# A change to a kernel

A Trainium2 kernel in raw Bass. Each change is traced through the code before it is run; then its result is given, and at the end why.

## The inputs

From the reference program:

~~~python
D_MODEL = 1024
BATCH = 1
SEQ = 512
DEPTH = 1
HG_HEADS = 8
HG_HEAD_DIM = 128
HG_WIDTH = HG_HEADS * HG_HEAD_DIM
HG_CHUNK = 64
LRU_WIDTH = D_MODEL
LRU_HEADS = 8
LRU_HEAD_DIM = LRU_WIDTH // LRU_HEADS
LRU_CONV = 4
LRU_C = 8.0
CONV_WIDTH = D_MODEL
CONV_KERNEL = 31
N_BRANCH = 3
D_FF = 2816
MIX_COLS = (4 * HG_WIDTH) + (2 * LRU_WIDTH) + (2 * CONV_WIDTH) + (N_BRANCH * D_MODEL)
_first_inputs = first_inputs
_narrow_inputs = first_inputs
GRID_W = 64
CTX_LEN = 256
A_HEADS = 8
A_HEAD_DIM = 64
D_A = A_HEADS * A_HEAD_DIM
LORA_W = 64
LORA_A = 64
LORA_G = 128
B_HEADS = 8
B_HEAD_DIM = 64
D_B = B_HEADS * B_HEAD_DIM
WIN_H = 8
WIN_W = 16
N_EXPERTS = 16
N_GROUPS = 4
EXPERTS_PER_GROUP = N_EXPERTS // N_GROUPS
TOP_K = 2
D_EXPERT = 512
RMS_EPS = 1e-6
GN_EPS = 64e-5
IN_SPLITS = (D_A, D_A, D_A, 2 * LORA_W, 2 * LORA_A, LORA_G, D_B, D_B, D_B, D_MODEL, D_MODEL)
IN_COLS = sum(IN_SPLITS)
IN_OFFSETS = tuple(int(o) for o in np.cumsum(IN_SPLITS)[:-1])
def setup_inputs(seed=0):
    out = dict(first_inputs(seed))
    for name, value in second_inputs(seed + 1).items():
        if name != "x":
            out[name + "_2"] = value
    return out
def setup_inputs(seed=0):
    import zlib
    import numpy as np
    out = dict(_drawn_inputs(seed))
    spreads = {}
    factors = {'cv_dw_b': 3.132,
     'cv_ln_g': 4.837,
     'cv_ln_b': 4.827,
     'ctx_2': 8.0,
     'c_ctx_2': 8.0,
     'mod_b_2': 8.0,
     'norm1_g_2': 8.0,
     'norm2_g_2': 37.686,
     'rw_w0_2': 43.512,
     'rw_w_lora_b_2': 64.0,
     'rw_a0_2': 64.0,
     'rw_a_lora_b_2': 64.0,
     'rw_k_k_2': 64.0,
     'rw_k_a_2': 64.0,
     'rw_r_k_2': 3.138,
     'rw_ln_g_2': 64.0,
     'rw_ln_b_2': 64.0,
     'na_q_g_2': 8.0,
     'na_k_g_2': 8.0,
     'na_rpb_2': 8.0,
     'proj_b_2': 7.306,
     'router_bias_2': 8.0}
    for name, (base, spread) in spreads.items():
        noise = np.random.default_rng([zlib.crc32(name.encode()), seed]).standard_normal(out[name].shape)
        drawn = base * np.exp(spread * noise) if base else spread * noise
        out[name] = jnp.asarray(drawn.astype(out[name].dtype))
    for name, factor in factors.items():
        out[name] = (out[name] * factor).astype(out[name].dtype)
    return out
~~~

## The kernel

This version passes the check below. Parts that the changes do not touch are left out, as marked.

~~~python
from contextlib import ExitStack
import numpy as np
import concourse.bass as bass
from concourse import mybir
ALU = mybir.AluOpType
ACT = mybir.ActivationFunctionType
AX = mybir.AxisListType
F32 = mybir.dt.float32
U32 = mybir.dt.uint32
F32R = mybir.dt.float32r
P = 128
T = 512
TC = 256
TA = T + TC
D = 1024
DT = D // P
FF = 2816
FT = FF // P
HEADS = 8
SLAB = 8
RING = 4
E = 16
DE = 512
# ... lines 24 to 36 left out
for _n, _c in PAR:
    PAR_AT[_n] = _at
    _at += _c
# ... lines 40 to 46 stand in the diff
    SLAB_AT[_n] = _at
    _at += _c
N_SLABS = _at
# ... lines 50 to 56 stand in the diff
    def __init__(self, sem, names, base=0):
        self.sem, self.names, self.base = sem, names.split(), base
        assert len(set(self.names)) == len(self.names)
    def at(self, unit, name):
        return unit * len(self.names) + (self.base + self.names.index(name) + 1)
    def end(self, units):
        return self.base + units * len(self.names)
class Order:
    def __init__(self, sem, marks):
        self.sem = sem
        self.value = {mark: n + 1 for n, mark in enumerate(marks)}
        assert len(self.value) == len(marks)
    def at(self, name, unit):
# ... lines 70 to 76 stand in the diff
            return ctx.enter_context(nc.sbuf_tensor(name, shape, dt))
        def sem(name):
            return ctx.enter_context(nc.semaphore(name))
# ... lines 80 to 86 left out
        resid, resid_r = both_types("resid", [P, DT, T])
        xn, xn_r = both_types("xn", [P, DT, T])
# ... lines 89 to 91 left out
        ident = sb("ident", [P, P])
        shared = sb("shared", [P, 2432])
# ... lines 94 to 101 left out
        mem = sb("mem", [P, 69 * T])
        def part_of_mem(name, first, shape, dt=F32R):
            return nc.alloc_sbuf_tensor_at(name, [P] + shape, dt, offset=mem_at + 4 * first)
        big = mem[:, 0:32 * T].rearrange("p (b a t) -> p b a t", b=4, a=DT)
        work = mem[:, 32 * T:69 * T]
        hid_hi = part_of_mem("hid_hi", 0, [FT, T])
        hid_lo = part_of_mem("hid_lo", FT * T, [FT, T])
        ffn_xh = part_of_mem("ffn_xh", 2 * FT * T, [DT, T])
# ... lines 110 to 116 stand in the diff
        def col(name, i=0, n=1):
            a = PAR_AT[name]
            return pv[:, a + i:a + i + n] if isinstance(i, int) else pv[:, bass.ds(i + a, n)]
        slab_in = [sem(f"slab_in{r}") for r in range(RING)]
        slab_used = sem("slab_used")
# ... lines 122 to 124 left out
        setup = Steps(sem("setup_act"), "e lnu el")
        setup_v = Steps(sem("setup_dve"), "m t0 smx s1 lb omlb al u c sp0 sp1 sp2 sp3 sp4")
# ... lines 127 to 132 left out
        w_hi = sem("w_hi")
        w_lo = sem("w_lo")
        x_hi = sem("x_hi")
        x_lo = sem("x_lo")
# ... lines 137 to 143 left out
        def slab(part, j, i=0, per=0):
# ... lines 145 to 147 left out
        def use_slab(pe, part, j, i=0, per=0):
# ... lines 149 to 151 left out
        def f(ap):
            return ap.bitcast(F32)
        def split_hi(act, part, j, i=0, per=0):
            w = use_slab(act, part, j, i, per)
            act.activation(WHI.get(part, whi)[:, (SLAB_AT[part] + j) % RING, :, :], w, ACT.Copy).then_inc(w_hi, 1)
        def split_lo(pool, part, j, i=0, per=0):
            s = (SLAB_AT[part] + j) % RING
            pool.wait_ge(w_hi, i * per + (SPLIT_AT[part] + j + 1))
            pool.tensor_tensor(ring_r[:, s, :, :], ring[:, s, :, :], f(WHI.get(part, whi)[:, s, :, :]), ALU.subtract).then_inc(w_lo, 1)
        def use_split(pe, part, j, i=0, per=0):
            s = (SLAB_AT[part] + j) % RING
            pe.wait_ge(w_lo, i * per + (SPLIT_AT[part] + j + 1))
            return WHI.get(part, whi)[:, s, :, :], ring_r[:, s, :, :]
        def product(pe, bank, w, b, x_hi_, x_lo_, start, stop):
            hi, lo = w
            pe.matmul(bank, lo[:, b, :], x_hi_, start=start, stop=False, skip_group_check=True)
            pe.matmul(bank, hi[:, b, :], x_hi_, start=False, stop=False, skip_group_check=True)
            return pe.matmul(bank, hi[:, b, :], x_lo_, start=False, stop=stop, skip_group_check=True)
# ... lines 170 to 292 left out
        def ffn_pe(pe, n):
            part = f"ffn{n + 1}_in"
            base = n * FT
# ... lines 296 to 306 left out
            part = f"ffn{n + 1}_out"
# ... lines 308 to 332 left out
        def ffn_act(act, n):
            base = n * FT
            part = f"ffn{n + 1}_in"
# ... lines 336 to 350 left out
        def ffn_pool(pool, n):
            part = f"ffn{n + 1}_in"
# ... lines 353 to 357 left out
        def ffn_dve(dve, n):
            base = n * FT
# ... lines 360 to 386 left out
        hv.base = len(hv.names)
# ... lines 388 to 433 left out
        def hgrn_scores(pe, h, li):
            bank = 5 + li % 2
# ... lines 436 to 638 left out
        lv.base = len(lv.names)
# ... lines 640 to 661 left out
        def lru_proj(pe, j, j0, i, gates=None):
# ... lines 663 to 793 left out
                dve.wait_ge(la.sem, la.at(j, "mult"))
# ... lines 795 to 820 left out
        def merge_pe(pe):
            for n in range(STEPS):
                b, m = divmod(n, DT)
                pair = 2 * (n % 3)
# ... lines 825 to 855 left out
        def merge_act(act):
            def next_slab(j):
                if j < 2 * STEPS:
                    split_hi(act, "merge", j)
                elif j < 2 * STEPS + 4:
                    split_hi(act, "mix_out", j - 2 * STEPS)
            def high(m):
# ... lines 863 to 884 left out
        def merge_dve(dve):
            def low(n, k, src):
# ... lines 887 to 917 left out
        N0 = 22784
        sqc = mem[:, N0:N0 + DT * TC].rearrange("p (k t) -> p k t", t=TC)
        stdc = mem[:, N0 + DT * TC:N0 + DT * TC + TC]
        yb = mem[:, N0:N0 + 4 * T].rearrange("p (k t) -> p k t", t=T)
# ... lines 922 to 928 left out
        mask_in = sem("mask_in")
# ... lines 930 to 939 left out
        v2_act = sem("v2_act")
        v2_dve = sem("v2_dve")
        spilled = sem("spilled")
        xh2 = part_of_mem("xh2", 49 * T, [DT, T])
        hch = part_of_mem("hch", 44 * T + T // 2, [DT, TC])
        hcl = part_of_mem("hcl", 20736, [DT, TC])
# ... lines 946 to 949 left out
        def mod_rows(pe, groups):
            for n in groups:
                if n >= 2:
                    pe.wait_ge(row_act, n - 1)
                for j in range(4):
# ... lines 955 to 959 left out
                    ins.then_inc(slab_used, 1)
# ... lines 961 to 977 left out
        def mod_and_norms_act(act):
            def take(groups):
                for n in groups:
                    act.wait_ge(slab_used, SLAB_AT["mod"] + 4 * n + 4)
                    act.activation(modrow[:, n * T:(n + 1) * T], psum[0:2, 2 + n % 2, :], ACT.Copy).then_inc(row_act, 1)
# ... lines 983 to 985 left out
            for j in range(DT):
                act.activation(sqc[:, j, :], hc[:, j, :], ACT.Square).then_inc(cn_act.sem, 1)
            for j in range(DT):
                act.wait_ge(xn_ready, 3 * DT + j + 1)
                act.activation(xn[:, j, :], resid[:, j, :], ACT.Square).then_inc(sq_ready, 1)
# ... lines 991 to 993 left out
            act.activation(stdc, psum[:, 5, 0:TC], ACT.Sqrt, bias=eps[:, 0:1], scale=1.0 / D).then_inc(cn_act.sem, 1)
            take(range(7, 12))
        def mod_norm_dve(dve, n, gain, shift):
            def scaled(j):
                dve.scalar_tensor_tensor(xn[:, j, :], resid[:, j, :], gain(j), std[:, :], ALU.mult, ALU.mult).then_inc(mid, 1)
            def shifted(j):
                dve.wait_ge(mid, DT * (n - 4) + j + 1)
                dve.tensor_scalar(xn[:, j, :], xn[:, j, :], shift(j), None, ALU.add).then_inc(xn_ready, 1)
# ... lines 1002 to 1010 stand in the diff
                shifted(j - 1)
                if j >= 2:
                    low(j - 2)
# ... lines 1014 to 1018 left out
        def block2_pool(pool):
            pool.wait_ge(resid_ready, 3 * DT)
            pool.dma_start(shared[:, 0:11 * P], masks).then_inc(mask_in, 16)
            pool.dma_start(hc, ctx_t).then_inc(ctx_in, 16)
            pool.wait_ge(xn_ready, 4 * DT)
            pool.dma_start(spill, resid[:, :, :]).then_inc(spilled, 16)
# ... lines 1025 to 1040 left out
        def qk_sum(pe, n):
            pe.wait_ge(qk_act.sem, qk_act.at("sq", n))
            if n == 0:
                pe.wait_ge(mask_in, 16)
# ... lines 1045 to 1051 left out
        def qk_square(act, n):
# ... lines 1053 to 1061 left out
            act.activation(qk_scratch(n), src, ACT.Square).then_inc(qk_act.sem, 1)
        def qk_root(act, n):
            act.wait_ge(qk_pe, n + 1)
            dst = qk_scratch(n)
            if n < 4:
                act.activation(dst, psum[:, 5, :], ACT.Sqrt, bias=eps[:, 3:4], scale=1.0).then_inc(qk_act.sem, 1)
            else:
                act.activation(dst[:, 0:T], psum[:, 5, :], ACT.Sqrt, bias=eps[:, 0:1], scale=1.0 / 64)
                act.activation(dst[:, T:TA], psum[:, 6, 0:TC], ACT.Sqrt, bias=eps[:, 0:1], scale=1.0 / 64).then_inc(qk_act.sem, 1)
# ... lines 1071 to 1077 left out
        def block2_pe(pe):
            for t in range(23):
                w = use_split(pe, "in2", t)
                if t >= 2:
                    pe.wait_ge(in2_act, t - 1)
# ... lines 1083 to 1089 stand in the diff
                        pe.wait_ge(x_lo, INPUT_AT["ctx"] + DT)
                    if u >= 2:
# ... lines 1092 to 1094 left out
                ins.then_inc(slab_used, 1)
# ... lines 1096 to 1098 left out
            pe.wait_ge(in2_dve, 14)
            for s in range(4):
# ... lines 1101 to 1107 stand in the diff
                        pe.matmul(psum[:, tt, :], high[:, k, at], w_low[:, cols, :], start=k == 0, stop=False, skip_group_check=True)
                        pe.matmul(psum[:, tt, :], high[:, k, at], w_high[:, cols, :], start=False, stop=False, skip_group_check=True)
                        ins = pe.matmul(psum[:, tt, :], low[:, k, at], w_high[:, cols, :], start=False, stop=k == DT - 1,
                                        skip_group_check=True)
                ins.then_inc(slab_used, 1)
# ... lines 1113 to 1116 left out
        def block2_act(act):
            split_hi(act, "in2", 0)
            split_hi(act, "in2", 1)
            for j in range(DT):
                act.wait_ge(xn_ready, 4 * DT + j + 1)
                act.activation(xh2[:, j, :], xn[:, j, :], ACT.Copy).then_inc(x_hi, 1)
            split_hi(act, "in2", 2)
            split_hi(act, "in2", 3)
            for j in range(DT):
                act.wait_ge(cn_dve, 2 + DT + j)
                act.activation(hch[:, j, :], hc[:, j, :], ACT.Copy).then_inc(x_hi, 1)
            for t in range(23):
                act.wait_ge(slab_used, SLAB_AT["in2"] + t + 1)
                act.activation(Z[:, IN2[t], 0:T], psum[:, t % 2, :], ACT.Copy).then_inc(in2_act, 1)
                if t + 4 < 23:
                    split_hi(act, "in2", t + 4)
                else:
                    split_hi(act, "v2", t + 4 - 23)
                if t < 4:
                    qk_square(act, t)
                if 1 <= t < 9:
# ... lines 1138 to 1143 stand in the diff
            na_act(act)
            rwkv_act(act)
            merge2_act(act)
            moe_act(act)
        def block2_dve(dve):
# ... lines 1149 to 1166 left out
            for j in range(DT):
                dve.wait_ge(x_hi, INPUT_AT["ctx"] + j + 1)
                dve.tensor_tensor(hcl[:, j, :], hc[:, j, :], f(hch[:, j, :]), ALU.subtract).then_inc(x_lo, 1)
            for t in range(23):
                if IN2[t] in BOTH:
                    u = t - 4
                    dve.wait_ge(slab_used, SLAB_AT["in2"] + t + 1)
                    dve.tensor_copy(Z[:, IN2[t], T:TA], psum[:, 2 + u % 2, 0:TC]).then_inc(in2_dve, 1)
                if 1 <= t < 9:
                    qk_norm(dve, t - 1)
            dve.wait_ge(slab_used, SLAB_AT["v2"] + 4)
            for tt in range(3, 6):
                dve.tensor_copy(vB[:, tt, :], psum[:, tt, :]).then_inc(v2_dve, 1)
            na_dve(dve)
# ... lines 1181 to 1196 stand in the diff
                     + [("y", 3)])
        na_d = Order(sem("na_dve"), [(m, g) for g in range(2) for m in "abmn"] + [m for g in range(UNITS) for m in
                     [("d", g), ("i", g)] + ([("o", g - 1)] if g else []) + ([(n, g + 2) for n in "abmn"] if g + 2 < UNITS else [])]
                     + [("o", UNITS - 1)])
# ... lines 1201 to 1211 stand in the diff
                    pool.dma_start(rb[p % 2][:, hh, :, :], rpb[2 * p + hh].rearrange("p (j c) -> p j c", j=16)).then_inc(rb_in, 16)
                pool.wait_ge(rb_in, p * 32 + 32)
# ... lines 1214 to 1219 stand in the diff
                r = slice(64 * hh, 64 * hh + 64)
                if g == 0:
                    pe.wait_ge(qk_dve.sem, qk_dve.end())
                    pe.wait_ge(v2_act, 3)
                    pe.wait_ge(v2_dve, 3)
                if g >= 2:
                    pe.wait_ge(na_d.sem, na_d.at("b", g - 2))
                q = Z[r, 15 + p, qt * P:(qt + 1) * P]
                pe.matmul(psum[:, g % 2, :], q, Z[r, 19 + p, 0:T], start=True, stop=True)
# ... lines 1229 to 1235 stand in the diff
                    ins = pe.transpose(psum[:, 4 + kt // 4, (kt % 4) * P:(kt % 4 + 1) * P], sc[:, g % 2, kt * P:(kt + 1) * P],
                                       ident[:, :])
                ins.then_inc(na_p.sem, 1)
            def values(g):
                pe.wait_ge(na_a.sem, na_a.at("t", g))
                pe.wait_ge(na_d.sem, na_d.at("d", g))
                if g:
                    pe.wait_ge(na_d.sem, na_d.at("o", g - 1))
                first = pair(g) * P + 64 * head(g)
                for kt in range(6):
                    ins = pe.matmul(psum[:, 6, 0:64], pT[:, g % 2, kt * P:(kt + 1) * P], vB[:, kt, first:first + 64],
                                    start=kt == 0, stop=kt == 5)
# ... lines 1248 to 1267 stand in the diff
                u = g % 8
                act.wait_ge(na_d.sem, na_d.at("n", g))
                act.activation(sc[:, g % 2, :], sc[:, g % 2, :], ACT.Exp, bias=stat[:, 1, u:u + 1],
# ... lines 1271 to 1277 stand in the diff
                act.activation(pT[:, g % 2, 0:T], psum[:, 4, :], ACT.Copy).then_inc(na_a.sem, 1)
                if g + 1 < UNITS:
# ... lines 1280 to 1285 stand in the diff
            def logits(g):
                hh, qt, u = head(g), rows(g), g % 8
# ... lines 1288 to 1290 left out
                if u == 0:
                    dve.wait_ge(rb_pool, 2 * pair(g) + 2)
                dve.tensor_tensor(sc[:, g % 2, 0:T].rearrange("p (j c) -> p j c", j=8), psum[:, g % 2, :].rearrange("p (j c) -> p j c", j=8),
                                  rb[pair(g) % 2][:, hh, 7 - 2 * qt:15 - 2 * qt, :], ALU.add).then_inc(s, 1)
                dve.tensor_copy(sc[:, g % 2, T:TA], psum[:, 2 + g % 2, 0:TC]).then_inc(s, 1)
                dve.wait_ge(s, na_d.at("b", g))
                dve.tensor_reduce(stat[:, 0, u:u + 1], sc[:, g % 2, :], AX.X, ALU.max).then_inc(s, 1)
                dve.wait_ge(s, na_d.at("m", g))
                dve.tensor_scalar(stat[:, 1, u:u + 1], stat[:, 0, u:u + 1], -1.0, None, ALU.mult).then_inc(s, 1)
            def out(g):
                hh, qt, u = head(g), rows(g), g % 8
# ... lines 1302 to 1307 stand in the diff
                u = g % 8
                dve.wait_ge(na_p.sem, na_p.at("t", g))
                dve.tensor_copy(pT[:, g % 2, T:TA], psum[:, 5, 0:TC]).then_inc(s, 1)
                dve.wait_ge(na_a.sem, na_a.at("e", g))
                dve.reciprocal(stat[:, 3, u:u + 1], stat[:, 2, u:u + 1]).then_inc(s, 1)
# ... lines 1313 to 1318 left out
        L = 64
# ... lines 1320 to 1367 left out
            def at(self, c, n):
                return self.value[c, n]
# ... lines 1370 to 1384 left out
                       + ("kt0", "kt1"))
        kn_act = Steps(sem("keynorm_act"), "s0 s1 s2 s3 l0 l1 l2 l3 r0 r1 r2 r3")
# ... lines 1387 to 1392 stand in the diff
                return (c - 4) * L if d == 0 else T - L - (c - 4) * L
            return T + c * L if d == 0 else TA - L - c * L
        def seq(base, c, d):
            o = first_token(c, d)
            src = kkn if base is None else Z[:, base:base + 4, :]
            return src[:, :, o:o + L]
        def y_chunk(c, d):
            n = c - 4 if d == 0 else 11 - c
# ... lines 1401 to 1406 stand in the diff
            pool.wait_ge(kn_dve.sem, kn_dve.end(1))
            pool.memset(st[0], 0.0).then_inc(rz, 1)
# ... lines 1409 to 1411 left out
            for c in range(NCH):
                for d in range(2):
# ... lines 1414 to 1420 left out
                    pool.tensor_tensor(half(exb, d), half(csb, d), bd(sgb[d][:, 0:4 * L]), ALU.subtract).then_inc(pool_p.sem, 1)
# ... lines 1422 to 1443 left out
        def rwkv_act(act):
            s = kn_act.sem
            act.preload_act_table_set("natural_log_exp_and_others")
            for t in range(4):
                act.wait_ge(kn_dve.sem, kn_dve.at(0, f"k{t}"))
                act.activation(knt[:, t, :], kkn[:, t, :], ACT.Square).then_inc(s, 1)
# ... lines 1450 to 1478 left out
            def unit(c):
# ... lines 1480 to 1482 left out
                act.activation(XX[c % 2].rearrange("p (n t) -> p n t", n=16), eye, ACT.Copy).then_inc(act_m.sem, 1)
            def pair_copy(c, name, dst):
                act.wait_ge(pe_m.sem, pe_m.at(c, name))
                act.activation(dst[c % 2], psum[:, M_BANK[name], :], ACT.Copy).then_inc(act_m.sem, 1)
# ... lines 1487 to 1527 left out
        def rwkv_pe(pe):
            for t in range(4):
# ... lines 1530 to 1535 stand in the diff
            pe.wait_ge(lora_in, 48)
            pe.wait_ge(rz, 3)
# ... lines 1538 to 1542 left out
            def tiles(n, bank, *terms, start=None, at=None):
                first = n * L if at is None else at
# ... lines 1545 to 1744 left out
        def rwkv_dve(dve):
# ... lines 1746 to 1762 left out
                dve.tensor_copy(wab[:, d, 4:8], col("a0", 4 * d, 4)).then_inc(s, 1)
# ... lines 1764 to 1824 left out
            def level_x(c, l):
                for d in range(2):
                    wait(pe_l, c, f"W{l}{d}")
                    wait(dve_m, c, "X") if l == 1 else wait(dve_l, c, f"x{l - 1}{d}")
                    first = 4 * L if l == 5 else 0
# ... lines 1830 to 1922 left out
        rk3 = mem[:, 15 * TA + 3200:15 * TA + 3200 + 2 * T].rearrange("p (b t) -> p b t", b=2)
        xa = Steps(sem("rwkv_out_act"), "sgl sq std g0 g1 g2 g3 " + " ".join(f"c{c}" for c in range(8)))
        xd = Steps(sem("rwkv_out_dve"), "sum mu cen var " + " ".join(f"p{q} r{q} b{q}" for q in range(4)) + " is "
# ... lines 1926 to 1931 stand in the diff
        def rwkv_out_pe(pe):
# ... lines 1933 to 1937 left out
            for q in range(4):
                pe.wait_ge(xd.sem, xd.at(0, f"r{q}"))
                pe.matmul(psum[:, 4 + q % 2, :], same_head, rk3[:, q % 2, :], start=True, stop=True).then_inc(xe.sem, 1)
            for c in range(8):
                pe.wait_ge(xd.sem, xd.at(0, f"yb{c}"))
# ... lines 1943 to 1947 left out
        def rwkv_out_act(act):
# ... lines 1949 to 1961 stand in the diff
                act.wait_ge(xe.sem, xe.at(0, f"g{q}"))
                act.activation(gat[:, q, :], psum[:, q, :], ACT.Copy).then_inc(s, 1)
            for c in range(8):
                act.wait_ge(xe.sem, xe.at(0, f"t{c}"))
# ... lines 1966 to 1972 stand in the diff
            dve.wait_ge(dve_s.sem, dve_s.end())
            dve.tensor_reduce(gst[:, 0, :], yrows, AX.X, ALU.add).then_inc(s, 1)
# ... lines 1975 to 1977 left out
            dve.tensor_tensor(yrows, yrows, gst[:, 0, :].unsqueeze(2).to_broadcast([P, 32, L]), ALU.subtract).then_inc(s, 1)
            dve.wait_ge(xa.sem, xa.at(0, "sq"))
            dve.tensor_reduce(gst[:, 1, :], ysq, AX.X, ALU.add).then_inc(s, 1)
# ... lines 1981 to 2002 left out
            for q in range(4):
                own(f"f{q}")
# ... lines 2005 to 2041 stand in the diff
            pe.wait_ge(xe.sem, xe.end(1))
# ... lines 2043 to 2062 stand in the diff
                w = use_split(pe, "out2", m)
                for k in range(DT):
                    if m == 0:
                        pe.wait_ge(x_lo, INPUT_AT["merged2"] + k + 1)
                    ins = product(pe, psum[:, m, :], w, k, m2h[:, k, :], m2l[:, k, :], k == 0, k == DT - 1)
                ins.then_inc(slab_used, 1)
                if m >= 2:
                    norm_sum(pe, 5, m - 2)
# ... lines 2071 to 2113 stand in the diff
                    low(m - 1)
            low(DT - 1)
            dve.wait_ge(reloaded, 16)
            for m in range(DT):
                dve.wait_ge(slab_used, SLAB_AT["out2"] + m + 1)
# ... lines 2119 to 2158 left out
        rs = Steps(sem("router_dve"), "lg den score sel hi lo top mid lo1 sec grp best eqg pick mxg ing pen mul msel "
# ... lines 2160 to 2368 left out
        def moe_act(act):
# ... lines 2370 to 2384 left out
            def store(b, used):
                act.wait_ge(e_used, used)
                if not is_block(b, 0):
                    act.wait_ge(y_st, b * 16)
                for n in range(2):
                    act.activation(y_t[:, n * T:(n + 1) * T], psum[:, 5 + n, :], ACT.Copy).then_inc(y_out, 1)
                act.wait_ge(y_out, b * 2 + 2)
                act.dma_start(ys_dram[bass.ds(b * P, P), :], y_t[:, :]).then_inc(y_st, 16)
# ... lines 2393 to 2418 left out
        def router_dve(dve):
# ... lines 2420 to 2433 left out
            gate = rt[9]
# ... lines 2435 to 2636 left out
def k_slabs(w):
    w = np.asarray(w)
    m = w.shape[1] // P
    return w.reshape(DT, P, m, P).transpose(2, 1, 0, 3)
def constants():
# ... lines 2642 to 2645 left out
    first = np.clip(q - 8, 0, 48)
# ... lines 2647 to 2652 left out
    return np.concatenate([m.astype(np.float32) for m in out], axis=1)
# ... lines 2654 to 2669 left out
    return np.concatenate([w, bias, order], axis=1)
def expert_slabs(i):
    first = np.stack([i["moe_w1_2"][0], i["moe_w3_2"][0]], axis=1).reshape(E, 2, 4, 2, P, DE)
    first = first.transpose(0, 1, 2, 4, 3, 5).reshape(E, 8, P, 2 * DE)
    second = i["moe_w2_2"][0].reshape(E, 4, P, D)
    return np.concatenate([first, second], axis=1).reshape(12 * E, P, D)
def lay_out(inputs):
    i = {k: np.asarray(v) for k, v in inputs.items()}
    parts = []
# ... lines 2679 to 2690 left out
    parts.append(i["mod_w_2"][0].reshape(4, 2, P, 12, T).transpose(3, 0, 2, 1, 4).reshape(48, P, SLAB, P))
    in2 = i["w_in_2"][0]
    parts.append(k_slabs(in2[:, 0:2944])[[15, 16, 17, 18, 19, 20, 21, 22, *range(4, 14), 0, 1, 2, 3, 14]])
# ... lines 2694 to 2700 stand in the diff
    two = lambda v: np.concatenate([v, v])
    table = {
# ... lines 2703 to 2729 left out
def kernel(**inputs):
    import concourse.bacc as bacc
    from concourse.bass_utils import run_bass_kernel_spmd
    arrays = {name: np.ascontiguousarray(a) for name, a in lay_out(inputs).items()}
# ... lines 2734 to 2739 stand in the diff
    hybrid_block_kernel(nc, **args)
    r = run_bass_kernel_spmd(nc, [arrays], core_ids=[0])
    got = np.asarray(r.results[0]["out"])
    return got.transpose(2, 1, 0).reshape(1, T, D)
~~~

## The check

Each version is built for the chip and then run in the instruction-level simulator with its race detector on. The run must end, and the outputs must be finite and agree with the reference within bounds. A version can fail by a data race, a semaphore race, a deadlock, NaN or inf, wrong values, a read of memory that it has not written, or a refusal by the build. The simulator fills memory that was never written with NaN and refuses most reads of bytes that still belong to an earlier tile.

## Change 1, to the kernel above

~~~diff
--- before.py
+++ after.py
@@ -40,7 +40,7 @@
 NPAR = _at
 PARTS = [("ffn1_in", 2 * FT), ("ffn1_out", FT), ("hgrn", 4 * HEADS), ("lru", 4 * DT), ("merge", 6 * DT),
          ("mix_out", DT), ("ffn2_in", 2 * FT), ("ffn2_out", FT), ("mod", 48), ("in2", 23), ("v2", 4),
-         ("merge2", 3 * DT), ("out2", DT)]
+         ("gates", 2 * DT), ("proj", DT), ("out2", DT)]
 SLAB_AT = {}
 _at = 0
 for _n, _c in PARTS:
@@ -50,7 +50,7 @@
 SPLIT_AT = {}
 _at = 0
 for _n, _c in PARTS:
-    if _n in ("ffn1_in", "ffn1_out", "ffn2_in", "ffn2_out", "merge", "mix_out", "in2", "v2", "merge2", "out2"):
+    if _n in ("ffn1_in", "ffn1_out", "ffn2_in", "ffn2_out", "merge", "mix_out", "in2", "v2", "gates", "proj", "out2"):
         SPLIT_AT[_n] = _at
         _at += _c
 class Steps:
@@ -70,7 +70,7 @@
         return self.value[name, unit]
     def end(self):
         return len(self.value)
-def hybrid_block_kernel(nc, stream, par, x_t, vbias, gate_w, masks, ctx_t, rpb, router_w, lora, experts, spill, xs_dram, ys_dram, out):
+def hybrid_block_kernel(nc, stream, par, x_t, vbias, gate_w, masks, ctx_t, rpb, router_w, lora, experts, spill, gates_dram, xs_dram, ys_dram, out):
     ctx = ExitStack()
     with ctx:
         def sb(name, shape, dt=F32):
@@ -110,7 +110,7 @@
         whi = part_of_mem("whi", 61 * T, [RING, SLAB, P])
         whi2 = part_of_mem("whi2", 57 * T, [RING, SLAB, P])
         whi3 = part_of_mem("whi3", 12 * T, [RING, SLAB, P])
-        WHI = {"in2": whi2, "v2": whi2, "merge2": whi3, "out2": whi3}
+        WHI = {"in2": whi2, "v2": whi2, "gates": whi2, "proj": whi3, "out2": whi3}
         y_hg, y_lru, y_cv, merged = (big[:, i, :, :] for i in range(4))
         gu = part_of_mem("gu", 52 * T, [2, T], F32)
         psum = ctx.enter_context(nc.psum_tensor("psum", [P, 8, T], F32))
@@ -1002,9 +1002,7 @@
             def low(j):
                 if n == 4:
                     dve.wait_ge(x_hi, INPUT_AT["in2"] + j + 1)
-                    dve.tensor_tensor(resid_r[:, j, :], xn[:, j, :], f(xh2[:, j, :]), ALU.subtract).then_inc(x_lo, 1)
-            if n == 4:
-                dve.wait_ge(spilled, 16)
+                    dve.tensor_tensor(xn_r[:, j, :], xn[:, j, :], f(xh2[:, j, :]), ALU.subtract).then_inc(x_lo, 1)
             scaled(0)
             for j in range(1, DT):
                 scaled(j)
@@ -1083,7 +1081,7 @@
                 for k in range(DT):
                     if t == 0:
                         pe.wait_ge(x_lo, INPUT_AT["in2"] + k + 1)
-                    ins = product(pe, psum[:, t % 2, :], w, k, xh2[:, k, :], resid_r[:, k, :], k == 0, k == DT - 1)
+                    ins = product(pe, psum[:, t % 2, :], w, k, xh2[:, k, :], xn_r[:, k, :], k == 0, k == DT - 1)
                 if IN2[t] in BOTH:
                     u = t - 4
                     if u == 0:
@@ -1101,7 +1099,7 @@
                 w_high, w_low = use_split(pe, "v2", s)
                 for tt in range(6):
                     at = slice(tt % 4 * P, tt % 4 * P + P)
-                    high, low = (xh2, resid_r) if tt < 4 else (hch, hcl)
+                    high, low = (xh2, xn_r) if tt < 4 else (hch, hcl)
                     for kk in range(2):
                         k = 2 * s + kk
                         cols = slice(4 * kk, 4 * kk + 4)
@@ -1138,6 +1136,8 @@
                     qk_root(act, t - 1)
                 if 4 <= t < 8:
                     qk_square(act, t)
+            for n in range(3):
+                split_hi(act, "gates", n)
             act.wait_ge(slab_used, SLAB_AT["v2"] + 4)
             for tt in range(3):
                 act.activation(vB[:, tt, :], psum[:, tt, :], ACT.Copy).then_inc(v2_act, 1)
@@ -1181,16 +1181,20 @@
             rwkv_dve(dve)
             merge2_dve(dve)
             moe_dve(dve)
-        A0 = N0 + 4 * T
-        sc = mem[:, A0:A0 + 2 * TA].rearrange("p (b k) -> p b k", b=2)
-        pT = mem[:, A0 + 2 * TA:A0 + 4 * TA].rearrange("p (b k) -> p b k", b=2)
-        osb = mem[:, A0 + 4 * TA:A0 + 4 * TA + T].rearrange("p (q c) -> p q c", q=4)
-        stat = mem[:, A0 + 4 * TA + T:A0 + 4 * TA + T + 32].rearrange("p (s u) -> p s u", s=4)
-        rb = [mem[:, at * T:(at + 4) * T].rearrange("p (h j c) -> p h j c", h=2, j=16) for at in (65, 58)]
+        att = resid[:, :, :].rearrange("p a t -> p (a t)")
+        sc = att[:, 0:2 * TA].rearrange("p (b k) -> p b k", b=2)
+        pT = att[:, 2 * TA:4 * TA].rearrange("p (b k) -> p b k", b=2)
+        osb = att[:, 4 * TA:4 * TA + T].rearrange("p (q c) -> p q c", q=4)
+        stat = att[:, 4 * TA + T:4 * TA + T + 32].rearrange("p (s u) -> p s u", s=4)
+        tanh_sb = [shared[:, 11 * P + n * T:11 * P + (n + 1) * T] for n in range(2)]
+        GATES = 2 * DT
+        gate_tanh = sem("gate_tanh")
+        gate_stored = [sem(f"gate_stored{n}") for n in range(2)]
+        rb = [mem[:, at * T:(at + 4) * T].rearrange("p (h j c) -> p h j c", h=2, j=16) for at in (65, 61)]
         UNITS = 32
         pair, head, rows = lambda g: g // 8, lambda g: g // 4 % 2, lambda g: g % 4
         na_p = Order(sem("na_pe"), [("s", 0), ("s", 1)] + [m for g in range(UNITS) for m in
-                     [("t", g)] + ([("s", g + 2)] if g + 2 < UNITS else []) + ([("y", pair(g) - 1)] if g and g % 8 == 0 else []) + [("o", g)]]
+                     [("t", g)] + ([("s", g + 2)] if g + 2 < UNITS else []) + [("o", g)] + ([("y", pair(g) - 1)] if g and g % 8 == 0 else [])]
                      + [("y", 3)])
         na_a = Order(sem("na_act"), [("e", 0)] + [m for g in range(UNITS) for m in
                      [("t", g)] + ([("e", g + 1)] if g + 1 < UNITS else []) + ([("y", pair(g) - 1)] if g and g % 8 == 0 else [])]
@@ -1201,11 +1205,7 @@
         rb_in = sem("rb_in")
         rb_pool = sem("rb_pool")
         def na_pool(pool):
-            pool.wait_ge(mask_in, 16)
-            for p in range(4):
-                if p == 1:
-                    pool.wait_ge(v2_act, 3)
-                    pool.wait_ge(v2_dve, 3)
+            def biases(p):
                 if p >= 2:
                     pool.wait_ge(na_d.sem, na_d.at("a", 8 * p - 9))
                 for hh in range(2):
@@ -1214,6 +1214,22 @@
                 for hh in range(2):
                     pool.tensor_tensor(rb[p % 2][:, hh, :, :], rb[p % 2][:, hh, :, :], window.unsqueeze(1).to_broadcast([P, 16, 64]),
                                        ALU.add).then_inc(rb_pool, 1)
+            def store(n):
+                pool.wait_ge(gate_tanh, n + 1)
+                pool.dma_start(gates_dram[:, n, :], tanh_sb[n % 2]).then_inc(gate_stored[n % 2], 16)
+            pool.wait_ge(mask_in, 16)
+            biases(0)
+            biases(1)
+            for n in range(GATES):
+                split_lo(pool, "gates", n)
+                if n >= 4:
+                    store(n - 4)
+                if n == 8:
+                    biases(2)
+                if n == 12:
+                    biases(3)
+            for n in range(GATES - 4, GATES):
+                store(n)
         def na_pe(pe):
             def scores(g):
                 p, hh, qt = pair(g), head(g), rows(g)
@@ -1229,7 +1245,9 @@
                 pe.matmul(psum[:, 2 + g % 2, 0:TC], q, Z[r, 19 + p, T:TA], start=True, stop=True).then_inc(na_p.sem, 1)
             def turned_probs(g):
                 pe.wait_ge(na_a.sem, na_a.at("e", g))
-                if g:
+                if g % 8 == 1 and g > 8:
+                    pe.wait_ge(na_a.sem, na_a.at("y", pair(g) - 1))
+                elif g:
                     pe.wait_ge(na_a.sem, na_a.at("t", g - 1))
                     pe.wait_ge(na_d.sem, na_d.at("d", g - 1))
                 for kt in range(6):
@@ -1248,20 +1266,29 @@
                 ins.then_inc(na_p.sem, 1)
             def turned_out(p):
                 pe.wait_ge(na_d.sem, na_d.at("o", 8 * p + 7))
-                if p:
-                    pe.wait_ge(na_a.sem, na_a.at("y", p - 1))
                 for qt in range(4):
-                    ins = pe.transpose(psum[:, 7, qt * P:(qt + 1) * P], osb[:, qt, :], ident[:, :])
+                    ins = pe.transpose(psum[:, 4, qt * P:(qt + 1) * P], osb[:, qt, :], ident[:, :])
                 ins.then_inc(na_p.sem, 1)
+            def gate(g, part):
+                n, first = g // 2, 4 * (g % 2) + 2 * part
+                w = use_split(pe, "gates", n)
+                if n and first == 0:
+                    pe.wait_ge(gate_tanh, n)
+                for k in (first, first + 1):
+                    ins = product(pe, psum[:, 7, :], w, k, xh2[:, k, :], xn_r[:, k, :], k == 0, k == DT - 1)
+                if first == DT - 2:
+                    ins.then_inc(slab_used, 1)
             scores(0)
             scores(1)
             for g in range(UNITS):
                 turned_probs(g)
                 if g + 2 < UNITS:
                     scores(g + 2)
+                gate(g, 0)
+                values(g)
                 if g and g % 8 == 0:
                     turned_out(pair(g) - 1)
-                values(g)
+                gate(g, 1)
             turned_out(3)
         def na_act(act):
             def probs(g):
@@ -1271,7 +1298,12 @@
                                accum_out=stat[:, 2, u:u + 1]).then_inc(na_a.sem, 1)
             def out(p):
                 act.wait_ge(na_p.sem, na_p.at("y", p))
-                act.activation(yb[:, p, :], psum[:, 7, :], ACT.Copy).then_inc(na_a.sem, 1)
+                act.activation(yb[:, p, :], psum[:, 4, :], ACT.Copy).then_inc(na_a.sem, 1)
+            def gate(n):
+                act.wait_ge(slab_used, SLAB_AT["gates"] + n + 1)
+                if n >= 2:
+                    act.wait_ge(gate_stored[n % 2], 16 * (n // 2))
+                act.activation(tanh_sb[n % 2], psum[:, 7, :], ACT.Tanh, scale=0.5).then_inc(gate_tanh, 1)
             probs(0)
             for g in range(UNITS):
                 act.wait_ge(na_p.sem, na_p.at("t", g))
@@ -1280,6 +1312,10 @@
                     probs(g + 1)
                 if g and g % 8 == 0:
                     out(pair(g) - 1)
+                if g % 2:
+                    gate(g // 2)
+                elif g // 2 + 3 < GATES:
+                    split_hi(act, "gates", g // 2 + 3)
             out(3)
         def na_dve(dve):
             s = na_d.sem
@@ -1302,6 +1338,7 @@
                 dve.wait_ge(na_p.sem, na_p.at("o", g))
                 dve.wait_ge(s, na_d.at("i", g))
                 dve.tensor_scalar(osb[:, qt, 64 * hh:64 * hh + 64], psum[:, 6, 0:64], stat[:, 3, u:u + 1], None, ALU.mult).then_inc(s, 1)
+            dve.wait_ge(spilled, 16)
             logits(0)
             logits(1)
             for g in range(UNITS):
@@ -1387,6 +1424,7 @@
         kn_dve = Steps(sem("keynorm_dve"), "k0 k1 k2 k3 m0 m1 m2 m3 n0 n1 n2 n3 f0 f1 f2 f3 w0 w1 w2 w3")
         kn_pe = sem("keynorm_pe")
         rz = sem("rwkv_zeros")
+        gates_in = [sem(f"gates_in{b}") for b in range(2)]
         lora_in = sem("lora_in")
         def first_token(c, d):
             if emits(c):
@@ -1401,6 +1439,9 @@
             return yacc[:, n, :, :]
         def rwkv_pool(pool):
             pool.wait_ge(na_a.sem, na_a.end())
+            for n in range(2):
+                pool.wait_ge(gate_stored[n], 16 * DT)
+            pool.dma_start(xn[:, :, :], gates_dram[:, 1::2, :]).then_inc(gates_in[1], 16)
             pool.dma_start(wlo[0], lora[:, 0, :]).then_inc(lora_in, 16)
             pool.dma_start(wlo[1], lora[:, 1, :]).then_inc(lora_in, 16)
             pool.dma_start(wg, lora[:, 2, :].rearrange("p (a c) -> p a c", a=2)).then_inc(lora_in, 16)
@@ -1530,6 +1571,7 @@
                 pe.wait_ge(kn_act.sem, kn_act.at(0, f"s{t}"))
                 if t == 0:
                     pe.wait_ge(na_a.sem, na_a.end())
+                    pe.wait_ge(gate_tanh, GATES)
                     pe.wait_ge(na_d.sem, na_d.end())
                 pe.matmul(psum[:, 2 * t, :], same_head, knt[:, t, 0:T], start=True, stop=True)
                 pe.matmul(psum[:, 2 * t + 1, 0:TC], same_head, knt[:, t, T:TA], start=True, stop=True).then_inc(kn_pe, 1)
@@ -1926,6 +1968,7 @@
                    + " ".join(f"ya{c} yb{c}" for c in range(8)) + " f0 f1 f2 f3")
         xe = Steps(sem("rwkv_out_pe"), "g0 g1 g2 g3 b0 b1 b2 b3 " + " ".join(f"t{c}" for c in range(8)))
         xz = sem("ybd_zero")
+        gate_a = part_of_mem("gate_a", 57 * T, [DT, T], F32)
         ye = Steps(sem("rwkv_ya"), "y")
         ysq = res_f[:, T:T + 2048].rearrange("p (n v) -> p n v", v=L)
         yrows = yacc.rearrange("p c q v -> p (c q) v")
@@ -1949,13 +1992,10 @@
             s = xa.sem
             act.wait_ge(dve_s.sem, dve_s.end())
             act.activation(sgl, Z[:, 14, 0:T], ACT.Sigmoid).then_inc(s, 1)
-            for j in range(DT):
-                act.activation(xh3[:, j, :], xn[:, j, :], ACT.Copy).then_inc(m2x_act.sem, 1)
-                if j == 3:
-                    act.wait_ge(xd.sem, xd.at(0, "cen"))
-                    act.activation(ysq, yrows, ACT.Square).then_inc(s, 1)
             for q in range(4):
                 act.activation(ybh[:, q, :], yb[:, q, :], ACT.Copy).then_inc(m2x_act.sem, 1)
+            act.wait_ge(xd.sem, xd.at(0, "cen"))
+            act.activation(ysq, yrows, ACT.Square).then_inc(s, 1)
             act.wait_ge(xd.sem, xd.at(0, "var"))
             act.activation(gst[:, 2, :], gst[:, 1, :], ACT.Sqrt, bias=eps[:, 4:5], scale=1.0 / L).then_inc(s, 1)
             for q in range(4):
@@ -1966,7 +2006,7 @@
                 act.activation(ya[:, :, c * L:(c + 1) * L], bd(psum[:, 6 + c % 2, 0:4 * L]), ACT.Copy).then_inc(s, 1)
                 if c < 4:
                     act.wait_ge(xd.sem, xd.at(0, "b3"))
-                    split_hi(act, "merge2", c)
+                    split_hi(act, "proj", c)
         def rwkv_out_dve(dve):
             s = xd.sem
             own = lambda n: dve.wait_ge(s, xd.at(0, n))
@@ -2005,37 +2045,32 @@
                 dve.scalar_tensor_tensor(ya[:, q, :], ya[:, q, :], col("ln_b", q), gat[:, q, :], ALU.add, ALU.mult).then_inc(ye.sem, 1)
         def rwkv_out_pool(pool):
             pool.wait_ge(dve_s.sem, dve_s.end())
+            pool.dma_start(gate_a[:, :, :], gates_dram[:, 0::2, :]).then_inc(gates_in[0], 16)
             for n in range(2):
                 pool.memset(ybd[n], 0.0).then_inc(xz, 1)
         merged2 = mem[:, 0:DT * T].rearrange("p (m t) -> p m t", t=T)
         gs = mem[:, DT * T:DT * T + 4 * T].rearrange("p (b s t) -> p b s t", b=2, s=2)
-        m2a = Steps(sem("merge2_act"), "ga gb")
         m2d = Steps(sem("merge2_dve"), "a b s")
-        m2a.base, m2d.base = 2 * 2, 2 * 3
         reloaded = sem("reloaded")
-        xh3 = part_of_mem("xh3", 57 * T, [DT, T])
         ybh = part_of_mem("ybh", 65 * T, [4, T])
         ybl = part_of_mem("ybl", N0, [4, T])
         yah = part_of_mem("yah", 40 * T, [4, T])
         yal = part_of_mem("yal", 15 * TA, [4, T])
         m2h = part_of_mem("m2h", 49 * T, [DT, T])
         m2l = part_of_mem("m2l", 0, [DT, T])
-        m2x_act = Steps(sem("merge2_x_hi"), " ".join(f"x{j}" for j in range(DT)) + " b0 b1 b2 b3 a0 a1 a2 a3")
-        m2x_pool = Steps(sem("merge2_x_lo"), " ".join(f"x{j}" for j in range(DT)) + " b0 b1 b2 b3")
+        m2x_act = Steps(sem("merge2_x_hi"), "b0 b1 b2 b3 a0 a1 a2 a3")
+        m2x_pool = Steps(sem("merge2_x_lo"), "b0 b1 b2 b3")
         m2y_dve = sem("merge2_y_lo")
         def merge2_pool(pool):
-            for j in range(DT):
-                pool.wait_ge(m2x_act.sem, m2x_act.at(0, f"x{j}"))
-                pool.tensor_tensor(xn_r[:, j, :], xn[:, j, :], f(xh3[:, j, :]), ALU.subtract).then_inc(m2x_pool.sem, 1)
             for q in range(4):
                 pool.wait_ge(m2x_act.sem, m2x_act.at(0, f"b{q}"))
                 pool.tensor_tensor(ybl[:, q, :], yb[:, q, :], f(ybh[:, q, :]), ALU.subtract).then_inc(m2x_pool.sem, 1)
             for j in range(4):
-                split_lo(pool, "merge2", j)
+                split_lo(pool, "proj", j)
             pool.wait_ge(ye.sem, 4)
             pool.dma_start(resid[:, :, :], spill).then_inc(reloaded, 16)
-            for j in range(4, 3 * DT):
-                split_lo(pool, "merge2", j)
+            for j in range(4, DT):
+                split_lo(pool, "proj", j)
             for j in range(DT):
                 split_lo(pool, "out2", j)
         def merge2_pe(pe):
@@ -2043,20 +2078,15 @@
             pe.wait_ge(xa.sem, xa.at(0, "c7"))
             pe.wait_ge(m2x_pool.sem, m2x_pool.end(1))
             for m in range(DT):
-                bank = 4 * (m % 2)
-                if m >= 2:
-                    pe.wait_ge(m2d.sem, m2d.at(m - 2, "b"))
-                for g in range(2):
-                    w = use_split(pe, "merge2", 3 * m + g)
-                    for k in range(DT):
-                        ins = product(pe, psum[:, bank + g, :], w, k, xh3[:, k, :], xn_r[:, k, :], k == 0, k == DT - 1)
-                    ins.then_inc(slab_used, 1)
-                w = use_split(pe, "merge2", 3 * m + 2)
+                bank = 2 * (m % 4)
+                if m >= 4:
+                    pe.wait_ge(m2d.sem, m2d.at(m - 4, "b"))
+                w = use_split(pe, "proj", m)
                 if m == 0:
                     pe.wait_ge(m2y_dve, 4)
-                for b, high, low in ((0, yah, yal), (1, ybh, ybl)):
+                for b, high, low in ((1, ybh, ybl), (0, yah, yal)):
                     for k in range(4):
-                        ins = product(pe, psum[:, bank + 2 + b, :], w, 4 * b + k, high[:, k, :], low[:, k, :], k == 0, k == 3)
+                        ins = product(pe, psum[:, bank + b, :], w, 4 * b + k, high[:, k, :], low[:, k, :], k == 0, k == 3)
                 ins.then_inc(slab_used, 1)
             pe.wait_ge(m2d.sem, m2d.end(8))
             for m in range(DT):
@@ -2071,43 +2101,41 @@
             norm_sum(pe, 5, DT - 2)
             norm_sum(pe, 5, DT - 1)
         def merge2_act(act):
-            act.sem_inc(m2a.sem, m2a.base)
             for q in range(4):
                 act.wait_ge(ye.sem, q + 1)
                 act.activation(yah[:, q, :], ya[:, q, :], ACT.Copy).then_inc(m2x_act.sem, 1)
             def high(m):
                 act.wait_ge(m2d.sem, m2d.at(m, "s"))
-                act.activation(m2h[:, m, :], merged2[:, m, :], ACT.Copy).then_inc(x_hi, 1)
+                act.activation(m2h[:, m, :], merged2[:, m, :], ACT.Copy, scale=0.5).then_inc(x_hi, 1)
             def next_slab(j):
-                if j < 3 * DT:
-                    split_hi(act, "merge2", j)
-                elif j < 4 * DT:
-                    split_hi(act, "out2", j - 3 * DT)
+                if j < DT:
+                    split_hi(act, "proj", j)
+                else:
+                    split_hi(act, "out2", j - DT)
             for m in range(DT):
-                if m >= 2:
-                    act.wait_ge(m2d.sem, m2d.at(m - 2, "s"))
-                for g in range(2):
-                    act.wait_ge(slab_used, SLAB_AT["merge2"] + 3 * m + g + 1)
-                    act.activation(gs[:, m % 2, g, :], psum[:, 4 * (m % 2) + g, :], ACT.Sigmoid).then_inc(m2a.sem, 1)
-                    next_slab(3 * m + 4 + g)
                 if m:
                     high(m - 1)
-                next_slab(3 * m + 6)
+                next_slab(m + 4)
             high(DT - 1)
         def merge2_dve(dve):
             s = m2d.sem
-            dve.sem_inc(s, m2d.base)
             for q in range(4):
                 dve.wait_ge(m2x_act.sem, m2x_act.at(0, f"a{q}"))
                 dve.tensor_tensor(yal[:, q, :], ya[:, q, :], f(yah[:, q, :]), ALU.subtract).then_inc(m2y_dve, 1)
             def low(m):
                 dve.wait_ge(x_hi, INPUT_AT["merged2"] + m + 1)
-                dve.tensor_tensor(m2l[:, m, :], merged2[:, m, :], f(m2h[:, m, :]), ALU.subtract).then_inc(x_lo, 1)
+                dve.scalar_tensor_tensor(m2l[:, m, :], merged2[:, m, :], 0.5, f(m2h[:, m, :]),
+                                         ALU.mult, ALU.subtract).then_inc(x_lo, 1)
             for m in range(DT):
-                dve.wait_ge(slab_used, SLAB_AT["merge2"] + 3 * m + 3)
-                for g, name in enumerate(("ga", "gb")):
-                    dve.wait_ge(m2a.sem, m2a.at(m, name))
-                    dve.tensor_tensor(gs[:, m % 2, g, :], gs[:, m % 2, g, :], psum[:, 4 * (m % 2) + 2 + g, :], ALU.mult).then_inc(s, 1)
+                if m == 0:
+                    for b in range(2):
+                        dve.wait_ge(gates_in[b], 16)
+                dve.wait_ge(slab_used, SLAB_AT["proj"] + m + 1)
+                if m >= 2:
+                    dve.wait_ge(s, m2d.at(m - 2, "s"))
+                for b, tanh in enumerate((gate_a, xn)):
+                    dve.scalar_tensor_tensor(gs[:, m % 2, b, :], tanh[:, m, :], 1.0, psum[:, 2 * (m % 4) + b, :],
+                                             ALU.add, ALU.mult).then_inc(s, 1)
                 dve.wait_ge(s, m2d.at(m, "b"))
                 dve.tensor_tensor(merged2[:, m, :], gs[:, m % 2, 0, :], gs[:, m % 2, 1, :], ALU.add).then_inc(s, 1)
                 if m:
@@ -2694,7 +2722,8 @@
     parts.append(in2[:, 2944:3456].reshape(4, 2, P, 4, P).transpose(0, 2, 1, 3, 4).reshape(4, P, SLAB, P))
     gates = k_slabs(in2[:, 3456:5504]).reshape(2, DT, P, SLAB, P)
     proj = np.concatenate([i["proj_a_2"][0], i["proj_b_2"][0]])
-    parts.append(np.concatenate([gates, k_slabs(proj)[None]]).transpose(1, 0, 2, 3, 4).reshape(-1, P, SLAB, P))
+    parts.append(gates.transpose(1, 0, 2, 3, 4).reshape(-1, P, SLAB, P))
+    parts.append(k_slabs(proj))
     parts.append(k_slabs(i["w_out_2"][0]))
     stream = np.concatenate(parts)
     assert stream.shape[0] == N_SLABS, (stream.shape, N_SLABS)
@@ -2734,6 +2763,7 @@
     nc = bacc.Bacc("TRN2", target_bir_lowering=False, num_devices=1)
     args = {name: nc.dram_tensor(name, list(a.shape), F32, kind="ExternalInput").ap() for name, a in arrays.items()}
     args["spill"] = nc.dram_tensor("spill", [P, DT, T], F32).ap()
+    args["gates_dram"] = nc.dram_tensor("gates_dram", [P, 2 * DT, T], F32).ap()
     args["xs_dram"] = nc.dram_tensor("xs_dram", [SLOTS + P, D], F32).ap()
     args["ys_dram"] = nc.dram_tensor("ys_dram", [SLOTS, D], F32).ap()
     args["out"] = nc.dram_tensor("out", [P, DT, T], F32, kind="ExternalOutput").ap()
~~~

### Trace

1. The hunks, in order.
   - PARTS, SPLIT_AT and WHI: "merge2" (24 slabs) becomes "gates" (16, on whi2) and "proj" (8, on whi3).
   - Signature and `kernel`: new DRAM tensor `gates_dram` [P,16,T].
   - `low` and the in2/v2 products: low parts go to `xn_r` in place instead of `resid_r`, and the early `spilled` wait goes.
   - `block2_act`: splits gates 0..2 before the v2 copies.
   - Attention buffers move into resid, `tanh_sb` goes into the tail of `shared`, `rb[1]` moves from 58T to 61T, and the `na_p` order swaps y and o.
   - `na_pool`, `na_pe`, `na_act`, `na_dve`: 16 gate products in bank 7, tanh, stores; turned output moves to bank 4; `spilled` wait at the head of `na_dve`.
   - `rwkv_pool`, `rwkv_pe`: reload of odd gates into xn; a `gate_tanh` wait.
   - `rwkv_out_*`: even gates into `gate_a` at 57T; xh3 copies removed.
   - `merge2_*`: only proj products; gates applied as tanh+1; 0.5 folded into `m2h` and `m2l`.
   - `lay_out`: stream reordered.

2. Counts. 16 + 8 = 24 = 3*DT, so N_SLABS is unchanged. The gates transpose (1,0) gives slab 2m+g, so even slabs are gate a and odd ones gate b. `gates_dram[:, 0::2, :]` goes to gate_a and `1::2` to xn, and merge reads `(gate_a, xn)` as b = 0, 1. That agrees with proj halves a and b.

3. In-place low. DVE writes `xn_r[:, j, :]` over xn after `x_hi >= INPUT_AT["in2"] + j + 1`, which Act raises after copying xn[j] to xh2[j]. Who needed whole xn later? Only the removed xh3 copies and the removed low split in `merge2_pool` among printed lines. PE waits on x_lo before its reads. Closed.

4. Attention in resid. Floats needed: 4*768 + 512 + 32 = 3616 of 4096. The spill DMA reads resid; DVE waits `spilled` 16 before `logits(0)`, the first writer of sc and stat. Act's Exp waits na_d "n", the first pT copy waits "t", osb waits "o": all follow DVE's wait. The old reader, PE's low product, now reads xn_r. Nothing remains uncovered.

5. `rb[1]` at 61T..65T lost the v2 waits. whi2 spans 57T..61T, so there is no overlap; xh2 ends at 57T. Old whi (61T) belongs to block 1, finished before resid_ready 3*DT, which Pool waited on. Could qk scratch lie there? Pool arrives after the v2 low splits, whose last slab needs in2 tile 22 used; PE at t = 17 needed in2_dve 12, which DVE raises after its last qk_norm at t = 8. Act's last qk_root was also earlier. That order holds without the removed waits.

6. tanh_sb: 11*128 = 1408, plus 1024 = 2432, exactly the width of shared. Masks end at 1408. Stores alternate slots; `gate(n)` for n >= 2 waits `gate_stored[n % 2] >= 16*(n//2)`, so n = 2 waits for store 0, n = 15 for 7 stores. Two stores on one semaphore are never both in flight, because store n+2 needs gate_tanh n+3, itself behind that wait. The warning in the Trainium skill's DMA page about sharing a semaphore between DMAs in flight is thus met.

7. Gate schedule. g = 0: slab 0, k 0..3; g = 1: k 4..7 and slab_used. start is at k = 0, stop at k = 7. Interleaved groups lie in other banks; the PSUM page of the Trainium skill says the clear covers only the output's bank. The next group waits `gate_tanh >= n`. Act splits 0..2 ahead, then slab g//2+3 at even g: g = 0 gives 3, g = 10 gives 8, g = 24 gives 15. Slab n reuses the slot of n-4, whose use ended at g = 2n-7; Act splits it at g = 2n-6. whi2 is safe the same way: the slab load follows slab_used.

8. Is there a cycle? Pool at n does split_lo, then store(n-4). PE needs w_lo n at g = 2n; Pool before it needs gate n-5, done at g = 2n-9. `gate(n)` needs store n-2, issued after split_lo n+2, whose high half Act made at g = 2n-2. biases(2) sits at n = 8 (Act g = 10), needing a7; DVE needs it for logits(16), at about g = 14. biases(3) sits at n = 12 (Act g = 18), needing a15, before logits(24) at about g = 22. The last stores 12..15 follow split_lo 15 (g = 24), which comes before gate 14 at g = 29. Initially, gates 0..2 need v2 slabs 0..2 used, which do not depend on the later v2 copies Act is yet to make. No cycle.

9. Bank 4 for y. At g = 8: turned_probs(8) fills banks 4 and 5; values(8) waits t8 and d8; then turned_out(0) writes bank 4. New na_p order t, s, o, y matches the code. turned_probs(9) waits Act's y0, which follows t8 in na_a; d8 was already waited on by values(8). Act's order t8, e9, y0 is right too, and y0 does not need t9. At the end, values(31) waited t31 before turned_out(3). g = 1 takes the elif. Closed.

10. Entering rwkv. PE adds `gate_tanh >= 16`, so bank 7 is free. Pool waits both gate_stored at 16*8 = 128 before refilling xn, so xn_r's reads and DRAM writes are over. Question: DVE may leave na_dve after o31 while PE still runs gate(31,1) from xh2 (49T) and whi2 (57T); does DVE's first rwkv write touch them? The location of kkn and DVE's opening lines are left out; no printed line puts a write there. Act's out(3) follows y3, hence the last gate product. This remains an open place, not a finding.

11. rwkv_out. gate_a fills 57T..65T after `dve_s.end()`, as xh3 did under the same condition; ybh starts at 65T. ysq still waits "cen", and sq keeps its place between sgl and std in xa. m2x names b, a match the new order, m2x_pool.end(1) = 4.

12. Merge. Proj m uses banks 2*(m%4), +1; m >= 4 waits b of m-4. DVE waits gates_in 16 each, slab_used, and s of m-2 before reusing gs. Each scalar_tensor_tensor into `gs` has one PSUM input, which is legal. (tanh+1)*psum sums to twice merged; m2h scales 0.5, m2l subtracts from 0.5*merged2. Steps a, b, s count 3 per m with base 0, end 24. next_slab covers proj 4..7 and out2 0..3, the same out2 slabs as before (old indices 24..27). m2l over merged2[m] comes after x_hi. Numbers agree.

13. Weighing: no printed line shows a failure. The riskiest new access is the bank 4 transpose of y, closed by `values(g)` waiting t and d and by `turned_probs` waiting y. What is left is the possible overlap in step 10, on unseen lines. The forecast is a pass, with a data race as the likeliest alternative.

Verdict before the run: it passes the check (chance of passing: 73 in 100).

### Result

The version failed with a data race.

~~~text
RaceCondition: Single-core race (core 0)
WRITE(mem) without proper synchronization with prior op READ(whi2_56) which is Pool instruction #296, but this WRITE is only synchronized with Pool instructions through #292. The current op is SDMA packets on SWDGE queue 0 (qPoolDynamic) engines 0,1,2,3,4,5,6,7,8,9,10,11,12,13,14,15 (#15 on engine 0).
Prior Instruction I-1415 :  PL TensorTensor wait:S[w_hi]>=215 out=[dt.float32r@ring_r_49_set+2048:[[4096, 128], [1, 1024]]] in=[dt.float32@ring_set+2048:[[4096, 128], [1, 1024]], dt.float32@whi2_56_set+2048:[[4096, 128], [1, 1024]]] op=AluOpType.subtract  update:S[w_lo]++1
Current Instruction I-1422 :  PL DMACopy out=[dt.float32@mem_set+31232:[[35328, 128], [1, 1024]]] in=[dt.float32@rpb_set+262144:[[1024, 128], [1, 1024]]] queue=qPoolDynamic mode=Copy oob_is_err=True cce_op=AluOpType.bypass single_packet=False ant_dge_precooked=False  update:S[rb_in]+=16
~~~

## Trying a fix

The current op is Pool's DMA from `rpb` into mem 31232 = 61T, the first half of `rb[1]`; the prior op is Pool's `split_lo` reading whi2 slot 2. `whi2` is [RING, SLAB, P], 4096 floats: 57T to 65T, not to 61T. Moving `rb[1]` to 61T puts it on slots 2 and 3, which the gates use throughout attention; the old waits would order only v2. A repair needs 4T free floats. `hcl` fills 20736 to N0 = 22784, exactly 2048, and dies with the last v2 slab, so `biases(1)` must wait for that. Likely nothing else lives there. The move into `resid` and the late gate products may also leave step 10's gap: if the left-out opening lines do not wait, DVE can enter `rwkv_dve` before `gate(31, 1)` and the y3 transpose finish. `na_a.end()` covers both.

~~~diff
--- before.py
+++ after.py
@@ -1179,4 +1179,5 @@
                 dve.tensor_copy(vB[:, tt, :], psum[:, tt, :]).then_inc(v2_dve, 1)
             na_dve(dve)
+            dve.wait_ge(na_a.sem, na_a.end())
             rwkv_dve(dve)
             merge2_dve(dve)
@@ -1191,5 +1192,5 @@
         gate_tanh = sem("gate_tanh")
         gate_stored = [sem(f"gate_stored{n}") for n in range(2)]
-        rb = [mem[:, at * T:(at + 4) * T].rearrange("p (h j c) -> p h j c", h=2, j=16) for at in (65, 61)]
+        rb = [mem[:, at:at + 4 * T].rearrange("p (h j c) -> p h j c", h=2, j=16) for at in (65 * T, 20736)]
         UNITS = 32
         pair, head, rows = lambda g: g // 8, lambda g: g // 4 % 2, lambda g: g % 4
@@ -1207,4 +1208,6 @@
         def na_pool(pool):
             def biases(p):
+                if p == 1:
+                    pool.wait_ge(slab_used, SLAB_AT["v2"] + 4)
                 if p >= 2:
                     pool.wait_ge(na_d.sem, na_d.at("a", 8 * p - 9))
~~~

`rb[1]` now ends at 22784, where `yb` begins, and touches no whi2 slot. PE finishes v2 without any gate slab, so Pool's new wait closes no cycle; DVE's wait needs nothing more from DVE. The main risk is a left-out buffer in 20736 to 22784, though `hcl` excludes one alive through v2. A second risk is a hidden race over `resid`, the tail of `shared` or the late stores. A pass is likelier than not. Chance of passing: 72 in 100.

The patched version passed the check.

The run confirms that the new place of `rb[1]` with the `slab_used` wait cures the reported race; the patched version was not run on a chip. Holding `biases(1)` back for "v2" also holds back the gates' `split_lo`, which follow it in Pool's order. The wait before `rwkv_dve(dve)` rests on a guess at left-out lines: "DVE can enter `rwkv_dve`" early was never shown to harm. No run tested that wait alone, and it may be more order than needed.

## Why change 1 failed

The deciding rule, that a write races with an earlier read of the same bytes when nothing synchronises the two, comes from the message. Before the change, the waits on `v2_act` and `v2_dve` protected `rb[1]`, and later slabs used `whi3`.

A chip would be harmed. Gate slab 4 (slot 3) is written at Act's g = 2, after `biases(1)` and before `logits(12)` reads those bytes.

The trace in hindsight. Step 5 went wrong: "whi2 spans 57T..61T, so there is no overlap". Old `whi`, of the same shape at 61T, ends exactly at the 69T end of `mem`, and step 11 itself gave `gate_a` 57T..65T for the same number of floats. With the right size, the removed `pool.wait_ge(v2_act, 3)` and `pool.wait_ge(v2_dve, 3)` would have stood out as the guard against v2's use of these bytes, and the gates' use of them as one that even those waits would not order. With `whi2` wrongly set aside, step 5 weighed their removal only against `xh2`, the old `whi` and qk scratch.

Step 7's "whi2 is safe the same way" is false too: it followed the slab users alone, while the bias DMA writes slots 2 and 3. Step 13's "no printed line shows a failure" is false for the same reason: the printed shape and offsets show the overlap, and the diff shows the dropped waits. Step 4 rightly cleared the resid buffers. Step 10's open place was never shown to be a fault; the patched version orders it all the same, so its pass does not decide the question.

To carry over. When a change moves a hand-placed buffer or drops waits that guard one, multiply out the full shape of each neighbour, all ring slots included, and list every live user of the overlapping bytes, also those that the same change keeps there longer.
